# A change to a kernel

A Trainium2 kernel in raw Bass. Each change is traced through the code before it is run; then its result is given, and at the end why.

## The inputs

From the reference program:

~~~python
D_MODEL = 1024
BATCH = 1
SEQ = 256
DEPTH = 2
N_HEADS = 8
N_KV_HEADS = 2
HEAD_DIM = 64
ATTN_WIDTH = N_HEADS * HEAD_DIM
KV_WIDTH = N_KV_HEADS * HEAD_DIM
WINDOW = 128
BLOCK = 128
ROPE_DIM = HEAD_DIM // 4
ROPE_THETA = 500000.0
CONV_WIDTH = D_MODEL - ATTN_WIDTH
CONV_K = 3
MIX_WIDTH = ATTN_WIDTH + CONV_WIDTH
IN_WIDTH = ATTN_WIDTH + 2 * KV_WIDTH + 3 * CONV_WIDTH
SPLITS = (ATTN_WIDTH, ATTN_WIDTH + KV_WIDTH, ATTN_WIDTH + 2 * KV_WIDTH,
          ATTN_WIDTH + 2 * KV_WIDTH + CONV_WIDTH, ATTN_WIDTH + 2 * KV_WIDTH + 2 * CONV_WIDTH)
N_EXPERT_GROUPS = 4
EXPERTS_PER_GROUP = 8
N_EXPERTS = N_EXPERT_GROUPS * EXPERTS_PER_GROUP
TOP_K = 2
D_EXPERT = 512
MOE_BLOCK = 256
EPS = 1e-6
NEG_INF = -1e30
HEAD_DIM_2 = 128
ATTN_WIDTH_2 = N_HEADS * HEAD_DIM_2
IDX_HEADS = 16
IDX_DIM = 64
TOPK_MAX = 256
Q_BLOCK = 128
D_RNN = 1408
RNN_BLOCKS = 16
RNN_BLOCK_DIM = D_RNN // RNN_BLOCKS
CONV_WIDTH_2 = 4
LRU_C = 8.0
ROPE_THETA_2 = 10000.0
NORM_EPS = 1e-6
def setup_inputs(seed=0):
    out = dict(first_inputs(seed))
    for name, value in second_inputs(seed + 1).items():
        if name != "x":
            out[name + "_2"] = value
    return out
def setup_inputs(seed=0):
    import zlib
    import numpy as np
    out = dict(_drawn_inputs(seed))
    spreads = {}
    factors = {'attn_sink': 8.0,
     'norm_conv_out': 3.192,
     'b_router_group': 6.436,
     'b_router_expert': 4.127,
     'norm_g_2': 2.76,
     'conv_b_2': 3.291,
     'b_rg_2': 8.0,
     'b_ig_2': 8.0,
     'final_g_2': 2.78}
    for name, (base, spread) in spreads.items():
        noise = np.random.default_rng([zlib.crc32(name.encode()), seed]).standard_normal(out[name].shape)
        drawn = base * np.exp(spread * noise) if base else spread * noise
        out[name] = __import__('jax').numpy.asarray(drawn.astype(out[name].dtype))
    for name, factor in factors.items():
        out[name] = (out[name] * factor).astype(out[name].dtype)
    return out
~~~

## The kernel

This version passes the check below. Parts that the changes do not touch are left out, as marked.

~~~python
from contextlib import ExitStack
import numpy as np
import concourse.bass as bass
from concourse import mybir
F32 = mybir.dt.float32
F32R = mybir.dt.float32r
I32 = mybir.dt.int32
ALU = mybir.AluOpType
ACT = mybir.ActivationFunctionType
AX = mybir.AxisListType
P = 128
SEQ = 256
NT = SEQ // P
D = 1024
KD = D // P
# ... lines 16 to 19 left out
HEADS = 8
HD1 = 64
KVH = 2
QW = HEADS * HD1
KVW = KVH * HD1
CW = D - QW
# ... lines 26 to 54 left out
RING = 6
RING2 = 4
CHUNKS = 4
EXTRA = 2
SLOT_F = 4096
BANKS = 8
IDLE_START, IDLE_EXPERTS, IDLE_MIXER, IDLE_BETWEEN, IDLE_ROUTER, IDLE_PICKS = 16, 16, 6, 36, 22, 9
# ... lines 62 to 79 left out
def psum_tiles():
    names = []
    for layer in range(DEPTH):
        for t in range(NT):
            names += [("hT", 2 * layer, 2 * t), ("hT", 2 * layer, 2 * t + 1), ("q", layer, t)]
# ... lines 85 to 95 left out
        names += [("hT", 2 * layer + 1, 0), ("hT", 2 * layer + 1, 1), ("logits", layer, 0)]
        names += [("hT", 2 * layer + 1, 2), ("hT", 2 * layer + 1, 3), ("rank", layer, 0)]
    for layer in range(DEPTH):
        names += [("hT", SECOND + layer, 0), ("hT", SECOND + layer, 1)]
        names += [("rope", layer, 0), ("hT", SECOND + layer, 2), ("hT", SECOND + layer, 3), ("rope", layer, 1)]
# ... lines 101 to 126 left out
    def __call__(self, ins, sem=None):
        sem = sem or self.own
# ... lines 129 to 137 left out
def program(nc, x_in, cols_in, rows_in, rope1_in, gains_in, router_in, w_in, w_out, w_gate, w_up, w_down,
            positions, w_in2, w_lru, w_oa, w_or, w_o, out):
    with ExitStack() as ctx:
        def sem(name):
            return ctx.enter_context(nc.semaphore(name))
        ring = ctx.enter_context(nc.sbuf_tensor("ring", [P, RING2, SLOT_F], F32))
        x = ctx.enter_context(nc.sbuf_tensor("x", [P, NT, D], F32))
        h = ctx.enter_context(nc.sbuf_tensor("h", [P, NT, D], F32))
        with nc.sbuf_tensor("hT", [P, KD, SEQ], F32) as hT:
# ... lines 147 to 151 left out
        before = ctx.enter_context(nc.sbuf_tensor("before", [P, P], F32))
# ... lines 153 to 171 left out
        with nc.sbuf_tensor("work", [P, WORK], F32) as work:
# ... lines 173 to 191 left out
        qkv = carve("mix1", NT, QW + 2 * KVW)
# ... lines 193 to 255 left out
                for name, at, *shape in parts:
                    if at > over:
                        once.enter_context(nc.sbuf_tensor(f"below_{name}", [P, at - over], F32))
                    got.append(once.enter_context(nc.sbuf_tensor(name, [P, *shape], F32R)))
                    over = at + int(np.prod(shape))
            return got
        ui_hi_rest, merged_lo_t, ui_lo, gated = over_work(("ui_hi_rest", 6 * SEQ, RT - KD, SEQ),
                                                          ("merged_lo_t", at_xc, KD, SEQ), ("ui_lo", at_ui, RT, SEQ),
                                                          ("gated", at_kT, 2, HEADS, SEQ))
        comb, = over_work(("comb", at_comb, 2, SEQ))
        ctx.enter_context(nc.sbuf_tensor("under_work", [P, WORK], F32))
        with nc.sbuf_tensor("ring_tail", [P, RING - RING2, SLOT_F], F32) as ring_tail:
            pass
        stream = ctx.enter_context(nc.sbuf_tensor("stream", [P, KD, 2, SEQ], F32R))
        hT_hi, hT_lo = stream[:, :, 0], stream[:, :, 1]
        w_hi = ctx.enter_context(nc.sbuf_tensor("w_hi", [P, CHUNKS, 512], F32R))
        w_lo = ctx.enter_context(nc.sbuf_tensor("w_lo", [P, CHUNKS, 512], F32R))
        banks = [ctx.enter_context(nc.psum_tensor(f"bank{b}", [P, 512], F32)) for b in range(BANKS)]
        psum_full = [sem(f"psum_full_{b}") for b in range(BANKS)]
        psum_read = [sem(f"psum_read_{b}") for b in range(BANKS)]
        x_loaded = [sem(f"x_loaded_{t}") for t in range(NT)]
        rope1_loaded = sem("rope1_loaded")
        consts_loaded = sem("consts_loaded")
        gain_loaded = sem("gain_loaded")
        gain_second_loaded = sem("gain_second_loaded")
        router_loaded = sem("router_loaded")
        router_scaled = sem("router_scaled")
        masks_ready = sem("masks_ready")
        own_dve = sem("dve_steps")
        own_act = sem("act_steps")
        own_pool = sem("pool_steps")
        sumsq_ready = sem("sumsq_ready")
        mean_ready = sem("mean_ready")
        rstd_ready = sem("rstd_ready")
        h_ready = sem("h_ready")
        roped1 = sem("roped1")
        conv_out = sem("conv_out")
        conv_sq = sem("conv_sq")
        negmax = sem("negmax")
        exps = sem("exps")
        probs = sem("probs")
        route_exp_in = sem("route_exp_in")
# ... lines 298 to 303 stand in the diff
        lam_exp = sem("lam_exp")
        decay_ready = sem("decay_ready")
        out_stored = sem("out_stored")
        SEGS = ["mix0", "moe0", "mix1", "moe1", "b2"]
        w_loaded = {s: [sem(f"w_loaded_{s}_{k}") for k in range(RING + EXTRA)] for s in SEGS}
        moe = [{n: sem(f"moe{l}_{n}") for n in ["picked", "gated", "full4", "full5", "full6", "full7", "read4", "read5", "read6",
                                                "read7", "silu", "y_hi", "scattered", "dve", "x_ready"]}
               for l in range(DEPTH)]
        roped2 = sem("roped2")
        hT_hi_ready = sem("hT_hi_ready")
        hT_lo_ready = sem("hT_lo_ready")
        chunk_hi = sem("chunk_hi")
        chunk_lo = sem("chunk_lo")
        chunk_used = sem("chunk_used")
        conv2_done = sem("conv2_done")
        tanh_ready = sem("tanh_ready")
        tanh_used = sem("tanh_used")
        root_ready = sem("root_ready")
        hidden_ready = sem("hidden_ready")
        relu_done = sem("relu_done")
        negmax2 = sem("negmax2")
        exps2 = sem("exps2")
        probs2 = sem("probs2")
        silu_gr = sem("silu_gr")
        silu_ga = sem("silu_ga")
        attn_gated = sem("attn_gated")
        sig_ready = sem("sig_ready")
        merged_ready = sem("merged_ready")
        xr_half = sem("xr_half")
        merged_hi = sem("merged_hi")
        merged_lo = sem("merged_lo")
        ui_hi_ready = sem("ui_hi_ready")
        ui_lo_ready = sem("ui_lo_ready")
        gated_hi = sem("gated_hi")
        gated_lo = sem("gated_lo")
        def bank(name):
            return banks[TILE[name] % BANKS]
        def hT_part(j):
            return hT[:, 4 * (j % 2):4 * (j % 2) + 4, j // 2 * P:(j // 2 + 1) * P]
        def uses(name):
            return TILE[name] // BANKS + 1
        def full(eng, name):
            eng.wait_ge(psum_full[TILE[name] % BANKS], uses(name))
        def emptied(eng, name):
            eng.wait_ge(psum_read[TILE[name] % BANKS], uses(name))
        def col(layer, name, k, rows_=slice(0, P)):
            a, n = COLS[name]
            return cols[rows_, layer, a + k:a + k + 1]
        SINK0 = DEPTH * ROUTER_W
        INV0 = SINK0 + DEPTH * HEADS
        def mixer_piece(j):
            return (j + RING - 1) % RING
        def mixer_count(j):
            return 32 if j == RING else 16
        MIX_PIECES = [("in", 0, QW), ("in", QW, 2 * KVW), ("in", QW + 2 * KVW + CW, CW),
                      ("in", QW + 2 * KVW + 2 * CW, CW), ("in", QW + 2 * KVW, CW), ("out", 0, 512), ("out", 512, 512)]
        MIX_LAST = [("q", 1), ("kv", 1), ("gc", 3), ("u", 3), ("gb", 3), ("out1", 3), ("out1", 7)]
        B2_PIECES = ([("in", Q2, 512), ("in", Q2 + 512, 512), ("in", K2, 512), ("in", K2 + 512, 512)]
                     + [("in", IQ2, 512), ("in", IQ2 + 512, 512), ("in", IK2, 128)]
                     + [("in", XR2, 512), ("in", XR2 + 512, 512), ("in", XR2 + 1024, 384)]
                     + [("in", V2, 512), ("in", V2 + 512, 512)]
                     + [("lru", 0, NBP * P), ("lru", 1, NBP * P)]
                     + [("in", GR2, 512), ("in", GR2 + 512, 512), ("in", GR2 + 1024, 384)]
                     + [("in", GA2, 512), ("in", GA2 + 512, 512)]
                     + [(kind, c0 + c, 256) for c in range(0, D, 256) for kind, c0 in (("in", MB2), ("or", 0))]
                     + [(kind, c0 + c, 256) for c in range(0, D, 256) for kind, c0 in (("in", MA2), ("oa", 0))]
                     + [("o", 0, 512), ("o", 512, 512)])
        NB2 = len(B2_PIECES)
        B2_LAST = ([("rope", c) for c in (1, 3, 5, 7, 9, 11, 13)] + [("xr", 3), ("xr", 7), ("xr", 10)]
                   + [("v", 1), ("v", 3)] + [("gates", RT - 1)] * 2 + [("gr", 1), ("gr", 3), ("gr", 5), ("ga", 3), ("ga", 7)]
                   + [("mb", 2 * (j // 2) + 1) for j in range(8)]
                   + [("ma", 2 * (j // 2) + 1) for j in range(8)] + [("out2", 1), ("out2", 3)])
        PROPE, PXR, PV, PLRU, PGR, PGA, PMB, PMA, PO = 0, 7, 10, 12, 14, 17, 19, 27, 35
        def piece(slot, k, n):
            if slot < RING2:
                words = ring[:, slot, 0:k * n]
            elif slot < RING:
                words = ring_tail[:, slot - RING2, 0:k * n]
            else:
                words = extra[:, slot - RING, 0:k * n]
            return words.rearrange("p (k n) -> p k n", k=k)
        def arrive2(eng, layer, j):
            at = layer * NB2 + j
            kind, _, n = B2_PIECES[j]
            eng.wait_ge(w_loaded["b2"][at % RING2], 16 * (at // RING2 + 1))
            if kind == "lru":
                return ring[:, at % RING2, 0:n].rearrange("p (b n) -> p b n", n=P)
            return piece(at % RING2, RT if kind == "or" else KD, n)
        def arrived_words(eng, layer, j):
            arrive2(eng, layer, j)
            return ring[:, (layer * NB2 + j) % RING2]
        SPLIT = ([(PROPE + c // 2, ("rope", c + 1), KD * 512) for c in range(2, 12, 2)]
                 + [(PXR, ("xr", 3), KD * 512), (PXR + 1, ("xr", 7), KD * 512), (PXR + 2, ("xr", 10), KD * 384)]
                 + [(PV, ("v", 1), KD * 512), (PV + 1, ("v", 3), KD * 512)]
                 + [z for pc in range(4) for z in ((PMB + 2 * pc, None, KD * 256),
                                                   (PMB + 2 * pc + 1, ("mb", 2 * pc + 1), RT * 256))]
                 + [z for pc in range(4) for z in ((PMA + 2 * pc, None, KD * 256),
                                                   (PMA + 2 * pc + 1, ("ma", 2 * pc + 1), KD * 256))]
                 + [(PO, ("out2", 1), KD * 512), (PO + 1, ("out2", 3), KD * 512)])
# ... lines 403 to 406 left out
            return KD if SPLIT[q][2] == KD * 384 else -(-SPLIT[q][2] // 512)
        CHUNK0 = [sum(chunks_of(z) for z in range(q)) for q in range(len(SPLIT) + 1)]
        MARKED0 = [sum(chunks_of(z) - (SPLIT[z][1] is not None) for z in range(q)) for q in range(len(SPLIT) + 1)]
        def chunk(layer, q, c):
            return layer * CHUNK0[-1] + CHUNK0[q] + c
        def chunk_left(eng, g):
            layer, r = divmod(g, CHUNK0[-1])
            q = next(z for z in range(len(SPLIT)) if r < CHUNK0[z + 1])
            c, tile = r - CHUNK0[q], SPLIT[q][1]
            if tile is not None and c == chunks_of(q) - 1:
                full(eng, (tile[0], layer, tile[1]))
            else:
                eng.wait_ge(chunk_used, layer * MARKED0[-1] + MARKED0[q] + c + 1)
        def chunk_words(words, q, c):
            n = SPLIT[q][2]
            return words[:, c * 512:min(c * 512 + 512, n)]
        T_XG, T_GU, T_HID, T_COMB, T_OUT, PAIR_TILES = 0, 2, 4, 5, 6, 8
        MOE_TILES = 4 * PAIR_TILES
        PER_BANK = MOE_TILES // MOE_BANKS
        PER_PAIR = 6
        TURN = 4 * PER_PAIR
        MOE_RING = RING + EXTRA
        ROUND_TRIPS = TURN // MOE_RING
        assert TURN % MOE_RING == 0
        def piece_last(n):
            pair, idx = n // PER_PAIR, n % PER_PAIR
            return PAIR_TILES * pair + (T_GU, T_GU, T_GU + 1, T_GU + 1, T_OUT + 1, T_OUT + 1)[idx]
        block = ctx.enter_context(nc.Block())
        @block.sync
        def _(sp):
            for t in range(NT):
                sp.dma_start(x[:, t], x_in[t * P:(t + 1) * P]).then_inc(x_loaded[t], 16)
            for dst, src in ((rows[:], rows_in), (cols[:], cols_in), (pos_i[:], positions)):
                sp.dma_start(dst, src).then_inc(consts_loaded, 16)
            def left_by_experts(layer, slot):
                m = piece_last(TURN - MOE_RING + slot)
                sp.wait_ge(moe[layer][f"full{4 + m % 4}"], last_turn * PER_BANK + (m // 4 + 1))
            def mixer(layer):
                for j, (kind, c0, n) in enumerate(MIX_PIECES):
                    slot = mixer_piece(j)
                    if j == RING:
                        full(sp, ("q", layer, 1))
# ... lines 449 to 455 stand in the diff
                if idx >= 4:
                    src = w_down[layer].rearrange("e (p k) n -> e p k n", p=P)
                    dst = piece(slot, FE, D)
                else:
                    src = (w_gate if idx % 2 == 0 else w_up)[layer].rearrange("e (p k) n -> e p k n", p=P)
                    dst = piece(slot, KD, DE)
                sp.dma_start(dst, src[e]).then_inc(w_loaded[f"moe{layer}"][slot], 16)
            def experts(layer):
                for n in range(TURN):
                    if n < RING:
                        nm, last_tile = MIX_LAST[n + 1]
                        full(sp, (nm, layer, last_tile))
                    elif n < MOE_RING:
                        emptied(sp, ("out1", layer, 7))
                    else:
                        m = piece_last(n - MOE_RING)
                        sp.wait_ge(moe[layer][f"full{4 + m % 4}"], m // 4 + 1)
                    expert_piece(layer, 0, n)
                sp.wait_ge(trips_ready, layer + 1)
                last = sp.value_load(trips_i[0:1, 1:2], min_val=GROUPS - 1, max_val=GROUPS * ROUNDS - 1)
                with sp.Fori(0, last) as i:
                    g = ((i + 1) % GROUPS) * PER_GROUP
                    for n in range(TURN):
                        m = piece_last((n - MOE_RING) % TURN)
                        sp.wait_ge(moe[layer][f"full{4 + m % 4}"],
                                   i * PER_BANK + (m // 4 + 1 + (PER_BANK if n >= MOE_RING else 0)))
                        expert_piece(layer, g, n)
                return last
            last_turn = None
            for layer in range(DEPTH):
                mixer(layer)
                last_turn = experts(layer)
            for layer in range(DEPTH):
                for j, (kind, c0, n) in enumerate(B2_PIECES):
                    at = layer * NB2 + j
                    slot = at % RING2
                    if at < RING2:
                        left_by_experts(DEPTH - 1, slot)
                    else:
                        nm, last = B2_LAST[(at - RING2) % NB2]
                        full(sp, (nm, (at - RING2) // NB2, last))
                    if kind == "lru":
                        dst, src = ring[:, slot, 0:n], w_lru[layer, c0]
                    elif kind == "or":
                        dst = piece(slot, RT, n)
                        src = w_or[layer].rearrange("(k p) n -> p k n", p=P)[:, :, c0:c0 + n]
                    else:
                        w = {"in": w_in2, "oa": w_oa, "o": w_o}[kind]
                        dst = piece(slot, KD, n)
                        src = w[layer].rearrange("(k p) n -> p k n", p=P)[:, :, c0:c0 + n]
                    sp.dma_start(dst, src).then_inc(w_loaded["b2"][slot], 16)
            for t in range(NT):
                sp.wait_ge(h_ready, NT * FINAL + t + 1)
                sp.dma_start(out[t * P:(t + 1) * P], h[:, t]).then_inc(out_stored, 16)
            sp.wait_ge(out_stored, 16 * NT)
        @block.gpsimd
        def _(pool):
# ... lines 513 to 536 left out
            def inverse_root(src, dst, n):
                pool.tensor_tensor(dst, src, power[:, 0:n], ALU.pow).then_inc(rstd_ready, 1)
# ... lines 539 to 563 left out
                inverse_root(stat[:, 8:12], stat[:, 12:16], 4)
                inverse_rms(2 * layer + 1)
                if layer + 1 < DEPTH:
                    full(pool, ("rank", layer, 0))
                    load_router(layer + 1)
            inverse_rms(BETWEEN)
            for layer in range(DEPTH):
                inverse_rms(SECOND + layer)
                for q in range(QPAIR):
                    w = arrive2(pool, layer, SPLIT[q][0])
                    for k in range(KD):
                        g = chunk(layer, q, k)
                        pool.wait_ge(chunk_hi, g + 1)
                        n = w.shape[2]
                        pool.tensor_tensor(w_lo[:, g % CHUNKS, 0:n], w[:, k], w_hi[:, g % CHUNKS, 0:n], ALU.subtract
                                           ).then_inc(chunk_lo, 1)
            inverse_rms(FINAL)
        @block.scalar
        def _(act):
            S = Steps(act, own_act)
            def load_gain(stage):
                if stage > 0:
                    act.wait_ge(h_ready, 2 * stage)
                act.dma_start(gain[:], gains_in[stage]).then_inc(gain_loaded, 16)
            def square(stage, t):
                S(act.activation(h[:, t], x[:, t], ACT.Square, accum_out=stat[:, t:t + 1]), sumsq_ready)
            def copy_hT(stage, *tiles):
                for j in tiles:
                    full(act, ("hT", stage, j))
                    act.copy(hT_part(j), bank(("hT", stage, j))[:].rearrange("p (a b) -> p a b", b=P)
                             ).then_inc(psum_read[TILE[("hT", stage, j)] % BANKS], 1)
            def empty(name, dst, src, func=ACT.Copy, **kw):
                full(act, name)
                act.activation(dst, src, func, **kw).then_inc(psum_read[TILE[name] % BANKS], 1)
            load_gain(0)
            act.dma_start(cos1, rope1_in[:, 0]).then_inc(rope1_loaded, 16)
            act.dma_start(sin1, rope1_in[:, 1]).then_inc(rope1_loaded, 16)
            def second_block_tables():
                act.wait_ge(consts_loaded, 48)
                act.wait_ge(lam_in, 1)
                act.activation(lam_t[:, 1], lam_t[:, 0], ACT.Exp, scale=-1.0).then_inc(lam_exp, 1)
                act.wait_ge(angles_ready, 1)
# ... lines 606 to 618 stand in the diff
                for t in range(NT):
                    empty(("q", layer, t), qkv[:, t, 0:QW], bank(("q", layer, t))[:])
                for t in range(NT):
                    empty(("kv", layer, t), qkv[:, t, QW:], bank(("kv", layer, t))[:, 0:2 * KVW])
                def gate_tile(nm, j):
                    if nm in ("gc", "gb"):
                        empty((nm, layer, j), (gc if nm == "gc" else gb)[:, j], bank((nm, layer, j))[:, 0:SEQ])
                gate_tile("gc", 0)
                gate_tile("gc", 1)
                for j in range(2):
                    empty(("qkT", layer, j), qT1[:, 2 * j:2 * j + 2].rearrange("p a b -> p (a b)"),
                          bank(("qkT", layer, j))[:])
                empty(("qkT", layer, 2), kT1.rearrange("p a b -> p (a b)"), bank(("qkT", layer, 2))[:])
                def exponentials(hh):
                    act.wait_ge(negmax, layer * HEADS + hh + 1)
                    st = stat[:, 16 + 8 * (hh % 2):24 + 8 * (hh % 2)]
                    for qb in range(NT):
                        S(act.activation(s1[:, hh % 2, qb], s1[:, hh % 2, qb], ACT.Exp, bias=st[:, 2 + qb:3 + qb],
                                         accum_out=st[:, 4 + qb:5 + qb]))
                    S(act.activation(st[:, 6:8], st[:, 2:4], ACT.Exp,
                                     bias=rows[:, SINK0 + layer * HEADS + hh:SINK0 + layer * HEADS + hh + 1]), exps)
                def convolved(f):
                    act.wait_ge(conv_out, 4 * layer + f + 1)
                    S(act.activation(sq[:, 4 + f], yc[:, f], ACT.Square))
                    S(act.activation(yT[:, 4 + f], yc[:, f], ACT.Copy, scale=col(layer, "g_conv", f)), conv_sq)
                exponentials(0)
                for hh in range(HEADS):
                    if hh == 6:
                        convolved(3)
                    empty(("PT1", layer, hh), pT1[:, hh % 2].rearrange("p a b -> p (a b)"),
                          bank(("PT1", layer, hh))[:])
                    if hh + 1 < HEADS:
                        exponentials(hh + 1)
                    for nm, j in BESIDE_HEAD[hh]:
                        gate_tile(nm, j)
                    if hh == 5:
                        for f in range(3):
                            convolved(f)
                    if hh % 2 == 1:
                        j = hh // 2
                        full(act, ("Y1", layer, j))
# ... lines 660 to 663 left out
                square(2 * layer + 1, 0)
                copy_hT(2 * layer + 1, 0, 1)
                emptied(act, ("out1", layer, 7))
                square(2 * layer + 1, 1)
                copy_hT(2 * layer + 1, 2)
# ... lines 669 to 677 left out
                def turn(i):
# ... lines 679 to 684 left out
                    for p in range(4):
# ... lines 686 to 689 left out
                        for side in range(2):
                            m = m0 + T_GU + side
                            up, gate = (slice(0, 64), slice(64, P)) if side == 0 else (slice(64, P), slice(0, 64))
# ... lines 693 to 710 left out
            for t in range(NT):
                act.wait_ge(moe[DEPTH - 1]["x_ready"], t + 1)
                square(BETWEEN, t)
            for layer in range(DEPTH):
                stage = SECOND + layer
                for t in range(NT):
# ... lines 717 to 720 left out
                    square(stage, t)
                    copy_hT(stage, *((0, 1) if t == 0 else (2,)))
                load_gain(stage + 1)
                for j in range(4):
                    emptied(act, ("hT", stage, j))
                act.copy(hT_hi, hT[:]).then_inc(hT_hi_ready, 1)
                def round_weights(q, k0, k1):
                    w = arrive2(act, layer, SPLIT[q][0])
                    for k in range(k0, k1):
# ... lines 730 to 812 left out
                def round_words(q, c0=0, c1=None):
                    words = arrived_words(act, layer, SPLIT[q][0])
                    for c in range(c0, chunks_of(q) if c1 is None else c1):
                        g = chunk(layer, q, c)
                        chunk_left(act, g - CHUNKS)
                        src = chunk_words(words, q, c)
                        act.copy(w_hi[:, g % CHUNKS, 0:src.shape[1]], src).then_inc(chunk_hi, 1)
# ... lines 820 to 852 left out
            for t in range(NT):
                emptied(act, ("out2", DEPTH - 1, 2 + t))
                square(FINAL, t)
        @block.vector
        def _(dve):
# ... lines 858 to 864 left out
            def scale_rows(stage, t, dst=h, k0=0, k1=KD):
# ... lines 866 to 871 left out
                if stage in FFN_STAGES:
                    into = into.rearrange("p (k q) -> p q k", k=KD)[:, :, k0:k1]
                    of, by = of.rearrange(by_row, k=KD)[:, :, k0:k1], by.rearrange(by_row, k=KD)[:, :, k0:k1]
# ... lines 875 to 880 left out
            def last_hT(stage):
                name = ("hT", stage, 3)
# ... lines 883 to 935 left out
            def first_mixer(layer):
# ... lines 937 to 944 left out
                heads = [qkv[:, t, 0:QW + KVW].rearrange("p (h d) -> p h d", d=HD1) for t in range(NT)]
# ... lines 946 to 960 left out
                S(dve.tensor_copy(kswap[:, :, 0:HD1], qkv[:, :, QW + HD1:QW + KVW]))
                S(dve.tensor_copy(kswap[:, :, HD1:], qkv[:, :, QW:QW + HD1]), roped1)
# ... lines 963 to 1022 left out
            def pick_first(dst, src, mx, idx, wide, far):
                n = src.shape[-1]
                S(dve.tensor_tensor(dst, src, mx.unsqueeze(2).to_broadcast([P, NT, n]), ALU.is_equal))
# ... lines 1026 to 1120 left out
            def experts(layer):
# ... lines 1122 to 1139 left out
                def turn(i, cur, nxt):
# ... lines 1141 to 1146 left out
                    for p in range(4):
# ... lines 1148 to 1151 left out
                        for side in range(2):
                            m = m0 + T_GU + side
                            up = slice(0, 64) if side == 0 else slice(64, P)
# ... lines 1155 to 1167 left out
                        for hf in range(2):
                            m = m0 + T_OUT + hf
                            cs = slice(hf * 512, (hf + 1) * 512)
# ... lines 1171 to 1186 left out
            def second(layer):
# ... lines 1188 to 1194 left out
                dve.tensor_tensor(hT_lo, hT[:], hT_hi, ALU.subtract).then_inc(hT_lo_ready, 1)
                for c in range(14):
# ... lines 1197 to 1204 left out
                    src = bank(name)[:, 0:nh * 2 * half].rearrange("p (h s d) -> p h s d", h=nh, s=2)
# ... lines 1206 to 1209 left out
                    for s in range(2):
                        S(dve.tensor_tensor(dst[:, :, s], src[:, :, s], cs, ALU.mult))
                        S(dve.tensor_tensor(tmp[:, :, s], src[:, :, 1 - s], sn, ALU.mult))
# ... lines 1213 to 1237 left out
                for j in range(12):
                    emptied(dve, ("dots", layer, j))
                    for piece_ in range(4 if j < 4 else 2):
                        if j < 4:
                            hd = 8 * (j // 2) + 2 * piece_ + j % 2
                            acc, src, qb = wk[:, 0, 0:P], relu[:, j % 2, piece_ * P:(piece_ + 1) * P], 0
                        else:
                            jj = j - 4
                            hd = 4 * (jj // 2) + 2 * piece_ + jj % 2
                            acc, src, qb = wk[:, 0, P:], relu[:, j % 2, piece_ * SEQ:(piece_ + 1) * SEQ], 1
                        lastp = piece_ == (3 if j < 4 else 1)
                        S.settle()
                        if hd == 0:
                            ins = dve.tensor_scalar(acc, src, iw[:, qb, hd:hd + 1], None, ALU.mult)
                        else:
                            ins = dve.scalar_tensor_tensor(out=acc, in0=src, scalar=iw[:, qb, hd:hd + 1], in1=acc,
# ... lines 1254 to 1258 left out
                for r in range(TOPK // 8):
                    a, b = r % 2, (r + 1) % 2
                    for sl in (slice(0, P), slice(P, 3 * P)):
# ... lines 1262 to 1264 left out
                    for sl in (slice(0, P), slice(P, 3 * P)):
# ... lines 1266 to 1325 left out
                def rest_of_words(q, c0=0, c1=None):
                    words = arrived_words(dve, layer, SPLIT[q][0])
                    for c in range(c0, chunks_of(q) if c1 is None else c1):
                        g = chunk(layer, q, c)
                        dve.wait_ge(chunk_hi, g + 1)
                        src = chunk_words(words, q, c)
                        n = src.shape[1]
                        dve.tensor_tensor(w_lo[:, g % CHUNKS, 0:n], src, w_hi[:, g % CHUNKS, 0:n], ALU.subtract
# ... lines 1334 to 1346 left out
                for part, (ks, hi) in enumerate(((slice(0, KD), act_hi[:]), (slice(KD, RT), ui_hi_rest[:]))):
                    dve.wait_ge(ui_hi_ready, 2 * layer + part + 1)
                    dve.tensor_tensor(ui_lo[:, ks], ui[:, ks], hi, ALU.subtract).then_inc(ui_lo_ready, 1)
# ... lines 1350 to 1356 left out
                for pair in range(PAIRS):
# ... lines 1358 to 1371 left out
                    if pair == 0:
                        for half in range(2):
                            hs = slice(4 * half, 4 * half + 4)
# ... lines 1375 to 1408 left out
        def _(pe):
            def claim(name):
                if TILE[name] >= BANKS:
                    pe.wait_ge(psum_read[TILE[name] % BANKS], uses(name) - 1)
            def done(mm, name):
                mm.then_inc(psum_full[TILE[name] % BANKS], 1)
            def keep_clock(name, n):
                claim(name)
                for _ in range(n):
                    pe.matmul(bank(name)[:, 0:P], zeros[:], ones[:], start=True, stop=True)
            def turn_h(stage, t, idle=0):
                if idle > 0:
                    after_experts = stage == SECOND or (stage > 0 and stage % 2 == 0)
                    keep_clock(next(("hT", stage, j) for j in range(2 * t, 4)
                                    if not after_experts or TILE[("hT", stage, j)] % BANKS >= MOE_BANKS), idle)
                pe.wait_ge(h_ready, NT * stage + t + 1)
                for j in (2 * t, 2 * t + 1):
                    name = ("hT", stage, j)
                    claim(name)
                    for k in range(4):
                        f = 4 * (j % 2) + k
                        mm = pe.transpose(bank(name)[:, k * P:(k + 1) * P], h[:, t, f * P:(f + 1) * P], ident[:])
                    done(mm, name)
                for j in (2 * t, 2 * t + 1):
                    emptied(pe, ("hT", stage, j))
            def by_token(name, w, n, t):
                claim(name)
                for k in range(KD):
                    mm = pe.matmul(bank(name)[:, 0:n], hT[:, k, t * P:(t + 1) * P], w[:, k, 0:n],
                                   start=(k == 0), stop=(k == KD - 1))
                done(mm, name)
            def by_feature(dst, w, f, rhs=None, nk=KD):
                rhs = hT if rhs is None else rhs
                for k in range(nk):
                    mm = pe.matmul(dst, w[:, k, f * P:(f + 1) * P], rhs[:, k], start=(k == 0), stop=(k == nk - 1))
                return mm
            def gather(dst, half, b):
                for kk in range(KD // 2):
                    k = half * KD // 2 + kk
                    for t in range(NT):
                        mm = pe.matmul(dst[:, kk * P:(kk + 1) * P], h[:, t, k * P:(k + 1) * P], pick[:, b, t],
                                       start=(t == 0), stop=(t == NT - 1))
                return mm
            pe.wait_ge(masks_ready, 1)
            for layer in range(DEPTH):
                seg = f"mix{layer}"
# ... lines 1455 to 1464 stand in the diff
                def gate_tile(nm, j):
                    w_ = arrive({"gc": 2, "u": 3, "gb": 4}[nm])
                    name = (nm, layer, j)
                    claim(name)
                    done(by_feature(bank(name)[:, 0:SEQ], w_, j), name)
                gate_tile("gc", 0)
                gate_tile("gc", 1)
                pe.wait_ge(roped1, layer + 1)
                for j in range(3):
                    name = ("qkT", layer, j)
                    claim(name)
                    for k in range(2):
                        for t in range(NT):
                            src = (qkv[:, t, (2 * j + k) * P:(2 * j + k + 1) * P] if j < 2 else
                                   (qkv[:, t, QW:QW + KVW] if k == 0 else kswap[:, t]))
                            mm = pe.transpose(bank(name)[:, k * SEQ + t * P:k * SEQ + (t + 1) * P], src, ident[:])
                    done(mm, name)
                for j in range(3):
                    emptied(pe, ("qkT", layer, j))
                def scores(hh):
                    name = ("S1", layer, hh)
                    claim(name)
                    r = slice(64 * (hh % 2), 64 * (hh % 2) + 64)
                    kk = kT1[r, 0 if hh % 2 == hh // 4 else 1]
                    for qb in range(NT):
                        mm = pe.matmul(bank(name)[:, qb * SEQ:(qb + 1) * SEQ], qT1[r, hh // 2, qb * P:(qb + 1) * P], kk,
                                       start=True, stop=True)
                    done(mm, name)
                def mixer_out(i):
                    hf, t, part = OUT1[i]
                    name = ("out1", layer, i)
                    w_ = arrive(5 + hf)
                    claim(name)
                    for j in range(4):
                        mm = pe.matmul(bank(name)[:], yT[:, 4 * part + j, t * P:(t + 1) * P], w_[:, 4 * part + j],
                                       start=(j == 0), stop=(j == 3))
                    done(mm, name)
                scores(0)
                gate_tile("u", 0)
                for hh in range(HEADS):
                    if hh + 1 < HEADS:
                        scores(hh + 1)
                    name = ("PT1", layer, hh)
                    claim(name)
# ... lines 1509 to 1513 left out
                    done(mm, name)
# ... lines 1515 to 1522 left out
                    if hh % 2 == 0:
                        claim(yn)
                    r = slice(64 * (hh % 2), 64 * (hh % 2) + 64)
                    v0 = QW + KVW + (hh // 4) * HD1
# ... lines 1527 to 1529 left out
                    if hh % 2 == 1:
                        done(mm, yn)
# ... lines 1532 to 1534 left out
                claim(name)
# ... lines 1536 to 1541 left out
                done(mm, name)
                def turn_x(t):
                    emptied(pe, ("out1", layer, 5 + 2 * t))
                    for j in (2 * t, 2 * t + 1):
                        name = ("hT", 2 * layer + 1, j)
                        claim(name)
# ... lines 1548 to 1550 left out
                        done(mm, name)
                def router_logits(t):
                    name = ("logits", layer, 0)
                    for j in (2 * t, 2 * t + 1):
                        emptied(pe, ("hT", 2 * layer + 1, j))
                    if t == 0:
                        claim(name)
                    for k in range(KD):
                        mm = pe.matmul(bank(name)[:, t * P:t * P + ROUTER_W], hT[:, k, t * P:(t + 1) * P], w_router[:, k],
# ... lines 1560 to 1568 left out
                done(router_logits(1), ("logits", layer, 0))
# ... lines 1570 to 1578 left out
                done(mm, name)
                M = moe[layer]
                seg = f"moe{layer}"
# ... lines 1582 to 1591 left out
                def turn(i, first):
# ... lines 1593 to 1601 left out
                    def weights_in(p, idx):
                        n = PER_PAIR * p + idx
                        pe.wait_ge(w_loaded[seg][n % MOE_RING], (i * ROUND_TRIPS + (n // MOE_RING + 1)) * 16)
                        return piece(n % MOE_RING, *((KD, DE) if idx < 4 else (FE, D)))
# ... lines 1606 to 1617 left out
                    for p in range(4):
# ... lines 1619 to 1625 left out
                        for side in range(2):
                            m = m0 + T_GU + side
                            up, gate = (slice(0, 64), slice(64, P)) if side == 0 else (slice(64, P), slice(0, 64))
# ... lines 1629 to 1661 left out
                        for hf in range(2):
                            for f in range(FE):
                                for side in range(2):
                                    r = slice(64 * side, 64 * side + 64)
# ... lines 1666 to 1685 left out
            for layer in range(DEPTH):
                def rnn_gates():
                    for j in range(6):
# ... lines 1689 to 1691 left out
                        claim(name)
                        for f in range(min(2, RT - 2 * j)):
                            mm = by_feature(bank(name)[:, f * SEQ:(f + 1) * SEQ], w_, 2 * (j % 2) + f)
                        done(mm, name)
                def turn_rope(c):
                    name = ("ropeT", layer, c)
                    claim(name)
# ... lines 1699 to 1701 left out
                    done(mm, name)
                def split_by_feature(q, f0, f1):
                    names = [("xr", layer, f) for f in range(f0, f1)]
                    for name in names:
                        claim(name)
                    for k in range(KD):
                        g = chunk(layer, q, k)
                        pe.wait_ge(chunk_lo, g + 1)
                        for f, name in enumerate(names):
                            fs = slice(f * P, (f + 1) * P)
# ... lines 1712 to 1715 left out
                            if k == KD - 1:
                                done(mm, name)
                        if k < KD - 1:
                            mm.then_inc(chunk_used, 1)
                def split_pair(pair, hi, lo, val_ready):
                    nm, j0 = ("mb", 2 * pair) if pair < 4 else ("ma", 2 * pair - 8)
                    names = [(nm, layer, j0), (nm, layer, j0 + 1)]
                    for name in names:
                        claim(name)
                    for part in range(2):
# ... lines 1726 to 1730 left out
                        for c in range(chunks_of(q)):
                            g = chunk(layer, q, c)
                            pe.wait_ge(chunk_lo, g + 1)
                            for k in range(2 * c, min(2 * c + 2, nk)):
                                for f in range(2):
                                    dst = bank(names[f])[:, part * SEQ:(part + 1) * SEQ]
                                    fs = slice((k % 2) * 256 + f * P, (k % 2) * 256 + (f + 1) * P)
# ... lines 1738 to 1742 left out
                                    if part == 1 and k == nk - 1:
                                        done(mm, names[f])
                            if part == 0 or c < chunks_of(q) - 1:
                                mm.then_inc(chunk_used, 1)
                def split_product(q, ready=None, x_hi=hT_hi, x_lo=hT_lo):
                    nm, last = SPLIT[q][1]
                    names = [(nm, layer, last - 1), (nm, layer, last)]
                    for name in names:
                        claim(name)
                    for k in range(KD):
# ... lines 1753 to 1756 left out
                        for t in range(NT):
                            dst, ts = bank(names[t])[:], slice(t * P, (t + 1) * P)
# ... lines 1759 to 1761 left out
                            if k == KD - 1:
                                done(mm, names[t])
# ... lines 1764 to 1766 left out
                for t in range(NT):
                    turn_h(SECOND + layer, t, IDLE_BETWEEN if layer == 0 and t == 0 else 0)
                    by_token(("rope", layer, t), w, 512, t)
                pe.wait_ge(hT_lo_ready, layer + 1)
                for c in range(2, 14, 2):
                    if c < 12:
                        split_product(c // 2 - 1)
                    else:
                        w = arrive2(pe, layer, PROPE + 6)
                        for t in range(NT):
                            by_token(("rope", layer, c + t), w, P, t)
# ... lines 1778 to 1787 left out
                for j in range(0, 12, 2):
                    names = [("dots", layer, j), ("dots", layer, j + 1)]
                    for n_ in names:
                        claim(n_)
                    cnt, w_ = (4, P) if j < 4 else (2, SEQ)
                    for k in range(cnt):
                        for odd in range(2):
# ... lines 1795 to 1798 left out
                            r = slice(64 * odd, 64 * odd + 64)
                            mm = pe.matmul(bank(names[odd])[:, k * w_:(k + 1) * w_], iqT[r, hd // 2, qb * P:(qb + 1) * P],
                                           ikT[r, 0:w_], start=True, stop=True)
                            if k == cnt - 1:
                                done(mm, names[odd])
                wr, wi = arrive2(pe, layer, PLRU), arrive2(pe, layer, PLRU + 1)
                pe.wait_ge(conv2_done, layer + 1)
                for j in range(RT):
                    name = ("gates", layer, j)
                    claim(name)
# ... lines 1809 to 1813 left out
                    done(mm, name)
                rnn_gates()
                def scores2(hh):
                    name = ("S2", layer, hh)
                    claim(name)
                    pe.matmul(bank(name)[:, 0:P], qT[:, hh, 0:P], kT[:, hh, 0:P], start=True, stop=True)
                    mm = pe.matmul(bank(name)[:, P:3 * P], qT[:, hh, P:], kT[:, hh], start=True, stop=True)
                    done(mm, name)
# ... lines 1822 to 1825 left out
                def gate(hh):
                    name = ("ga", layer, hh)
                    w_ = arrive2(pe, layer, PGA + hh // 4)
                    claim(name)
                    done(by_feature(bank(name)[:, 0:SEQ], w_, hh % 4), name)
                scores2(0)
                gate(0)
                for hh in range(HEADS):
# ... lines 1834 to 1836 left out
                    claim(name)
# ... lines 1838 to 1841 left out
                    done(pe.transpose(bank(name)[:, 2 * P:3 * P], s2[:, b, 2 * P:], ident[:]), name)
# ... lines 1843 to 1846 left out
                    claim(yn)
                    hs = slice(hh * HD2, (hh + 1) * HD2)
                    pe.matmul(bank(yn)[:, 0:SEQ], vv[:, 0, hs], pT2[:, b, 0:SEQ], start=True, stop=False)
                    done(pe.matmul(bank(yn)[:, P:SEQ], vv[:, 1, hs], pT2[:, b, 2 * P:], start=False, stop=True), yn)
# ... lines 1851 to 1905 left out
~~~

## The check

Each version is built for the chip and then run in the instruction-level simulator with its race detector on. The run must end, and the outputs must be finite and agree with the reference within bounds. A version can fail by a data race, a semaphore race, a deadlock, NaN or inf, wrong values, a read of memory that it has not written, or a refusal by the build. The simulator fills memory that was never written with NaN and refuses most reads of bytes that still belong to an earlier tile.

## Change 1, to the kernel above

~~~diff
--- before.py
+++ after.py
@@ -298,6 +298,7 @@
         route_exp_out = sem("route_exp_out")
         assign_ready = sem("assign_ready")
         trips_ready = sem("trips_ready")
+        q_first_half = sem("q_first_half")
         angles_ready = sem("angles_ready")
         tables2_ready = sem("tables2_ready")
         lam_in = sem("lam_in")
@@ -449,7 +450,11 @@
                     elif layer > 0:
                         left_by_experts(layer - 1, slot)
                     src = (w_in if kind == "in" else w_out)[layer].rearrange("(k p) n -> p k n", p=P)
-                    sp.dma_start(piece(slot, KD, n), src[:, :, c0:c0 + n]).then_inc(w_loaded[f"mix{layer}"][slot], 16)
+                    if j == 0:
+                        ks = slice(0, KD // 2)
+                        sp.dma_start(piece(slot, KD, n)[:, ks], src[:, ks, c0:c0 + n]).then_inc(q_first_half, 16)
+                    ks = slice(KD // 2 if j == 0 else 0, KD)
+                    sp.dma_start(piece(slot, KD, n)[:, ks], src[:, ks, c0:c0 + n]).then_inc(w_loaded[f"mix{layer}"][slot], 16)
             def expert_piece(layer, e0, n):
                 p, idx, slot = n // PER_PAIR, n % PER_PAIR, n % MOE_RING
                 e = e0 + (2 * p + (idx % 2 if idx >= 4 else idx // 2))
@@ -606,13 +611,16 @@
                 S(act.activation(sin2[:], sin2[:], ACT.Sin))
                 S(act.activation(cos2[:], cos2[:], ACT.Sin), tables2_ready)
             for layer in range(DEPTH):
-                for t in range(NT):
-                    if layer > 0:
+                if layer > 0:
+                    for t in range(NT):
                         act.wait_ge(moe[layer - 1]["x_ready"], t + 1)
-                    else:
+                        square(2 * layer, t)
+                        copy_hT(2 * layer, *((0, 1) if t == 0 else (2,)))
+                else:
+                    for t in range(NT):
                         act.wait_ge(x_loaded[t], 16)
-                    square(2 * layer, t)
-                    copy_hT(2 * layer, *((0, 1) if t == 0 else (2,)))
+                        square(0, t)
+                    copy_hT(0, 0, 1, 2)
                 load_gain(2 * layer + 1)
                 if layer == 0:
                     second_block_tables()
@@ -1455,10 +1463,29 @@
                 def arrive(j):
                     pe.wait_ge(w_loaded[seg][mixer_piece(j)], mixer_count(j))
                     return piece(mixer_piece(j), KD, MIX_PIECES[j][2])
-                for t in range(NT):
-                    turn_h(2 * layer, t, (IDLE_START if layer == 0 else IDLE_EXPERTS) if t == 0 else 0)
-                    w = arrive(0)
-                    by_token(("q", layer, t), w, 512, t)
+                if layer > 0:
+                    for t in range(NT):
+                        turn_h(2 * layer, t, IDLE_EXPERTS if t == 0 else 0)
+                        pe.wait_ge(q_first_half, 32)
+                        w = arrive(0)
+                        by_token(("q", layer, t), w, 512, t)
+                else:
+                    for t in range(NT):
+                        turn_h(0, t, IDLE_START if t == 0 else 0)
+                        claim(("q", 0, t))
+                    slot = mixer_piece(0)
+                    w = piece(slot, KD, QW)
+                    for k0 in (0, KD // 2):
+                        if k0 == 0:
+                            pe.wait_ge(q_first_half, 16)
+                        else:
+                            arrive(0)
+                        for t in range(NT):
+                            for k in range(k0, k0 + KD // 2):
+                                mm = pe.matmul(bank(("q", 0, t))[:], hT[:, k, t * P:(t + 1) * P], w[:, k],
+                                               start=(k == 0), stop=(k == KD - 1))
+                            if k0 > 0:
+                                done(mm, ("q", 0, t))
                 w = arrive(1)
                 for t in range(NT):
                     by_token(("kv", layer, t), w, 2 * KVW, t)
~~~

### Trace

1. The hunks in order.
 - New semaphore `q_first_half`.
 - SP `mixer`: piece j == 0 is loaded by two DMAs, k 0..3 on `q_first_half`, k 4..7 on `w_loaded[mix][slot]`; other j keep one DMA.
 - ACT start of mixer: layer 1 keeps `wait x_ready, square, copy_hT` per t; layer 0 does both squares, then `copy_hT(0, 0, 1, 2)`. Touches h, stat columns 0 and 1, hT, sumsq_ready and psum_read of banks 0, 1, 3.
 - PE start of mixer: layer 1 adds `pe.wait_ge(q_first_half, 32)`; layer 0 turns both token tiles first, then accumulates q in two halves of k, alternating ("q",0,0) and ("q",0,1).

2. Semaphore count. Printed: 16 psum, 2 x_loaded, 5*8 = 40 w_loaded, 2*15 = 30 moe, and 57 single names besides the new one, 145 in all. With the new one it is 146, against the 256 on the core, of which some are reserved. No shortage.

3. DMA operands. `mixer_piece(0)` = 5, so `piece(5, 8, 512)` lies in `ring_tail[:, 1, 0:4096]`. `[:, 0:4]` covers words 0..2047, `[:, 4:8]` covers 2048..4095. The source slices the same k. For j = 1..6, `slice(0, KD)` is the whole piece. Every byte has exactly one writer, and the shapes match: [128, 4, 512] on both sides for the halves. Partitions stay in dim 0.

4. Do counts on w_loaded[mix][5] still hold? Piece 0's second half gives 16, piece 6 (slot (6+5)%6 = 5) gives 32. `mixer_count(0)` = 16 and `mixer_count(6)` = 32. Piece 6 is issued only after `full(sp, ("q", layer, 1))`. So no increment of piece 6 can fill the wait for 16. Counts hold.

5. Can two DMAs in flight share q_first_half? The Trainium skill's DMA page warns that a wait may be met by partial completions of two DMAs on one semaphore. Layer 0 gives 16; layer 1's DMA is issued after `left_by_experts(0, 5)`, a wait for the last expert turn's PE tile. PE reaches that tile only after its own wait for 16 in layer 0. So the first 16 are complete before the next increments start, and the wait for 32 needs both. The suspicion is closed.

6. Overwriting of slot 5. Piece 6 writes all of the slot, including the half tracked by q_first_half. In layer 0, PE waits q_first_half 16, runs the first half, waits w_loaded 16, runs the second half, and then `done(mm, ("q", 0, 1))` on the very last matmul. The PE page states that matmuls complete in program order, so this increment covers all reads of both halves by both tiles. In layer 1 both waits stand before the first by_token. Write-after-read and write-after-write are ordered through SP's `full`. Both layer 1 half DMAs stand after the same left_by_experts wait, so the expert weights in slot 5 are finished for each.

7. PSUM banks. The names start hT0, hT1, q0, hT2, hT3, q1: tiles 0, 1, 2, 3, 4, 5, banks the same. `claim` waits only for TILE >= 8, so claims of q do nothing. Could two open groups destroy each other's has_written bits? q0 is in bank 2 and q1 in bank 5; `start` clears only its own bank by the PSUM page. The order is q0 k 0..3 (start at k 0), q1 k 0..3 (start at k 0), q0 k 4..7 (stop at 7), q1 k 4..7. No transpose or idle matmul sits between: idle matmuls go to ("hT",0,0), bank 0, before its transposes. Each sum has all eight products in the original order of k.

8. `done` fires only when k0 = 4, after k = 7: once per q tile, psum_full[2] = 1 and psum_full[5] = 1. This matches `uses` = 1 for ACT's `empty` and for SP. Doubling of the increment does not occur.

9. hT readiness. The q matmuls read hT[:, k, 0:128] and hT[:, k, 128:256]. turn_h ends with `emptied` for its two tiles, so all four copies are finished before the first product: ACT copies 0, 1, 2; tile 3 is left to the DVE by `last_hT`, whose body is partly left out but unchanged. Data are complete.

10. Does the new ACT order deadlock? ACT: x_loaded[0], square 0, x_loaded[1], square 1, then full(hT0). The squares wait on input DMAs that SP issues unconditionally at its start. PE turns t = 0 after h_ready 1, signals hT0 and hT1, waits for their copies; ACT has no remaining dependency before them. PE then waits h_ready 2, which rests on square 1, already done; it turns tiles 2 and 3, ACT copies 2, DVE copies 3. Nothing printed on the DVE's norm path needs q0 before h_ready 2. No cycle is seen.

11. Earlier square(0,1): does it collide with t = 0's normalization, now possibly concurrent? It writes h[:, 1] and stat[:, 1:2]; t = 0 uses h[:, 0] and stat column 0. PE reads h[:, 1] only after h_ready 2, which follows the scaling of row 1. The body of inverse_rms is left out, yet stage BETWEEN calls square for t 0 and 1 with only x_ready waits between, so the same functions are already exercised with the two squares back to back, and sumsq_ready rises in ACT order, 1 then 2. Nothing in the printed lines breaks.

12. Later neighbours. ACT's `load_gain(1)` waits h_ready 2 as before. ACT empties q0 and q1 after the tables, unchanged. PE's next work is `arrive(1)` and kv in banks 6 and 7, with unchanged counts. In layer 1, the `act.wait_ge(moe[0]["x_ready"], t + 1)` remains before each square; no wait was dropped. PE's idle arguments are IDLE_START and IDLE_EXPERTS at t = 0, as before.

13. Forecast. The riskiest new access is PE's read of the first half of slot 5, filled by a DMA of its own; `pe.wait_ge(q_first_half, 16)` or 32 covers it, and `done` of q1 protects it from piece 6. The remaining doubt is in the left-out normalization helpers. A pass is expected.

Verdict before the run: it passes the check (chance of passing: 93 in 100).

### Result

The version passed the check.

## Why change 1 passed

A near version failed with a semaphore race:

~~~text
SemaphoreRace: PE (I-6060) waits for semaphore $153 w_loaded_mix0_5 >= 16, which can be met by SP (I-57) (incremented it to 16) and also by SP (I-58) (incremented it to 32): on hardware the wait may pass after either.
~~~

From that version to this one:

~~~diff
--- before.py
+++ after.py
@@ -299,4 +299,5 @@
         assign_ready = sem("assign_ready")
         trips_ready = sem("trips_ready")
+        q_first_half = sem("q_first_half")
         angles_ready = sem("angles_ready")
         tables2_ready = sem("tables2_ready")
@@ -355,5 +356,5 @@
             return (j + RING - 1) % RING
         def mixer_count(j):
-            return 48 if j == RING else 32 if j == 0 else 16
+            return 32 if j == RING else 16
         MIX_PIECES = [("in", 0, QW), ("in", QW, 2 * KVW), ("in", QW + 2 * KVW + CW, CW),
                       ("in", QW + 2 * KVW + 2 * CW, CW), ("in", QW + 2 * KVW, CW), ("out", 0, 512), ("out", 512, 512)]
@@ -450,7 +451,9 @@
                         left_by_experts(layer - 1, slot)
                     src = (w_in if kind == "in" else w_out)[layer].rearrange("(k p) n -> p k n", p=P)
-                    for ks in ((slice(0, KD // 2), slice(KD // 2, KD)) if j == 0 else (slice(0, KD),)):
-                        sp.dma_start(piece(slot, KD, n)[:, ks], src[:, ks, c0:c0 + n]
-                                     ).then_inc(w_loaded[f"mix{layer}"][slot], 16)
+                    if j == 0:
+                        ks = slice(0, KD // 2)
+                        sp.dma_start(piece(slot, KD, n)[:, ks], src[:, ks, c0:c0 + n]).then_inc(q_first_half, 16)
+                    ks = slice(KD // 2 if j == 0 else 0, KD)
+                    sp.dma_start(piece(slot, KD, n)[:, ks], src[:, ks, c0:c0 + n]).then_inc(w_loaded[f"mix{layer}"][slot], 16)
             def expert_piece(layer, e0, n):
                 p, idx, slot = n // PER_PAIR, n % PER_PAIR, n % MOE_RING
@@ -1464,4 +1467,5 @@
                     for t in range(NT):
                         turn_h(2 * layer, t, IDLE_EXPERTS if t == 0 else 0)
+                        pe.wait_ge(q_first_half, 32)
                         w = arrive(0)
                         by_token(("q", layer, t), w, 512, t)
@@ -1473,5 +1477,8 @@
                     w = piece(slot, KD, QW)
                     for k0 in (0, KD // 2):
-                        pe.wait_ge(w_loaded[seg][slot], 16 if k0 == 0 else 32)
+                        if k0 == 0:
+                            pe.wait_ge(q_first_half, 16)
+                        else:
+                            arrive(0)
                         for t in range(NT):
                             for k in range(k0, k0 + KD // 2):
~~~

The easiest place to break is PE's early read of half of slot 5 while both halves are in flight. In the near version both DMAs incremented `w_loaded[...][slot]` by 16, and PE waited for 16 before k 0..3. The message says exactly that: the wait on `w_loaded_mix0_5 >= 16` "can be met by SP (I-57)" and "also by SP (I-58)". A count of 16 therefore did not name the first half.

In this version the first half has its own counter, `.then_inc(q_first_half, 16)`, and PE waits with `pe.wait_ge(q_first_half, 16)`. The second half alone brings `w_loaded` to 16, and piece 6, the next user of the slot, follows only after `full(sp, ("q", layer, 1))`. Hence `return 32 if j == RING else 16`. In layer 1 `arrive(0)` no longer counts the first half, and `pe.wait_ge(q_first_half, 32)` stands beside it. Layer 1's increment is issued only after expert tiles that follow PE's wait for 16.

The rule is in the message, and the Trainium skill's DMA page backs it: completion is not FIFO per issuing engine, and two DMAs in flight on one semaphore can fill each other's count. The near version on hardware: not run.

The trace in hindsight. The forecast was right. Step 5 decided it: it applies the DMA page's warning about a shared semaphore to `q_first_half` and orders layer 1's increment behind PE's wait for 16. Steps 4 and 6 do the same for `w_loaded` in slot 5 and for the overwrite by piece 6. The recount agrees: 16 + 2 + 40 + 30 + 57 = 145 semaphores, 146 with the new one; hT and q tiles in banks 0 to 5. Left-out lines carry part of step 9 (DVE copies tile 3), step 11 (the normalization helpers) and step 12 (kv in banks 6 and 7). The result settles the doubt over the helpers for this check.

To carry over. When one load is split into two DMAs and a consumer starts after the first, check that each early wait has a semaphore no other DMA increments, unless that increment is ordered after the wait or after the increments that the wait counts. Check too that every other consumer of the whole piece is now ordered after both.
